# One transformer layer with two attention kinds and a 32-expert feed-forward

A Trainium2 kernel in Tile, and a series of changes to it. Each change is traced through the code, then its result is given.

The kernel computes attention and the first layer norm, routes 512 tokens to 32 experts and runs one expert per step of the loop over `s`. Each step's three weight matrices are loaded into six of the eight `ring` tiles, while `gather` fetches that expert's rows from `x1d` into the single `xg` slot and `load_x` transposes them. TensorE works through eight one-bank PSUM tiles of tag `b`; ScalarE and VectorE evacuate them, and pairs of experts, all but the last pair, are added to `acc` by one-hot matmuls in `Combine`. Experts with more rows than their capacity are finished by `overflow`, inside a conditional block before the last step, and the tail applies the second layer norm. Dependencies between tile accesses order the engines, and a tile of a one-slot tag waits until the previous holder's last reader is done.

## The inputs

The reference program's inputs, by name, type and shape:

~~~text
x: float32 [1, 512, 1024]
positions: int32 [1, 512]
w_in: float32 [1, 1024, 1952]
q_a_norm: float32 [1, 256]
w_q_b: float32 [1, 256, 768]
kv_a_norm: float32 [1, 128]
w_kv_b: float32 [1, 128, 1024]
w_o: float32 [1, 1024, 1024]
ln1_g: float32 [1, 1024]
ln1_b: float32 [1, 1024]
w_router: float32 [1, 1024, 32]
b_router: float32 [1, 32]
w_gate: float32 [1, 32, 1024, 1024]
b_gate: float32 [1, 32, 1024]
w_up: float32 [1, 32, 1024, 1024]
b_up: float32 [1, 32, 1024]
w_down: float32 [1, 32, 1024, 1024]
b_down: float32 [1, 32, 1024]
ln2_g: float32 [1, 1024]
ln2_b: float32 [1, 1024]
~~~

## The kernel

This version passes the check below. Parts that the changes do not touch are left out, as marked.

~~~python
import math
from contextlib import ExitStack
import numpy as np
import concourse.bass as bass
import concourse.tile as tile
from concourse import mybir
from concourse._compat import with_exitstack
F32 = mybir.dt.float32
F32R = mybir.dt.float32r
BF16 = mybir.dt.bfloat16
I32 = mybir.dt.int32
AF = mybir.ActivationFunctionType
ALU = mybir.AluOpType
AX = mybir.AxisListType
PSUM = bass.MemoryType.PSUM
DRAM = bass.MemoryType.DRAM
P = 128
T = 512
NT = T // P
D = 1024
KD = D // P
E = 32
FF = 1024
DN_ALPHA = 2.0 ** 0.25
NLARGE = 16
NFIX = 1
NEG = -1.0e30
NBMAX = 64
RANK_OF_STEP = [0, 1]
# ... lines 30 to 32 left out
LARGE = [r < NLARGE for r in RANK_OF_STEP]
_C = {}
def _const_array():
    cols = []
    def put(name, a):
        a = np.asarray(a, np.float32)
        off = sum(c.shape[1] for c in cols)
        _C[name] = (off, a.shape[1])
        cols.append(a)
    p = np.arange(P)
    put("ident", np.eye(P))
    put("iota", np.tile(np.arange(T)[None, :], (P, 1)))
    ia = (500000.0 ** (-np.arange(0, 32, 2) / 32.0)).astype(np.float32)
    ib = (500000.0 ** (-np.arange(0, 16, 2) / 16.0)).astype(np.float32)
    put("invrow", np.tile(np.concatenate([ia, ib])[None, :], (P, 1)))
# ... lines 48 to 55 left out
    put("keyrow", np.tile(key[None, :], (P, 1)))
# ... lines 57 to 64 left out
    put("seqrow", np.tile(seq[None, :], (P, 1)))
    put("iodup", np.tile(np.concatenate([np.arange(64)] * 2 + [np.arange(64, 96)] * 4)[None, :], (P, 1)))
    put("j64", np.tile((64.0 * np.arange(8))[None, :], (P, 1)))
    return np.ascontiguousarray(np.concatenate(cols, 1))
CONST = _const_array()
def _const_bf16():
    import ml_dtypes
    p = np.arange(P)
    a = np.concatenate([np.eye(P), np.where(p[None, :] <= p[:, None], 0.0, NEG), p[:, None] < p[None, :],
                        np.ones((P, P))], 1)
    return np.ascontiguousarray(a.astype(ml_dtypes.bfloat16))
CONSTB = _const_bf16()
@with_exitstack
def kernel_body(ctx: ExitStack, tc: tile.TileContext, a: dict, out: bass.AP, dbg=None):
    nc = tc.nc
    dbg = dbg or {}
    V, S, G, PE = nc.vector, nc.scalar, nc.gpsimd, nc.tensor
    cp = ctx.enter_context(tc.tile_pool(name="cp", bufs=1))
    ring = ctx.enter_context(tc.tile_pool(name="ring", bufs=8))
    dr = ctx.enter_context(tc.tile_pool(name="dr", bufs=1, space=DRAM))
    def rtile(name, dt=F32):
        return ring.tile([P, 4096], dt, tag="ring", name=name)
    NW = CONST.shape[1]
    x1d = dr.tile([T, D], F32, name="x1d")
    hxh, hxl = rtile("hxh", F32R), rtile("hxl", F32R)
    hq, hk, hwk, hwv, hat, hpt = (rtile(n) for n in ("hq", "hk", "hwk", "hwv", "hat", "hpt"))
    def k8(ap):
        return ap.rearrange("p (k t) -> p k t", k=KD)
# ... lines 93 to 101 left out
    cst = cp.tile([P, NW], F32, name="cst")
    def C(name):
        o, n = _C[name]
        return cst[:, o:o + n]
    post = cp.tile([P, NT], I32, name="post")
    gT = cp.tile([P, 3], F32, name="gT")
    cstb = cp.tile([P, 4, P], BF16, name="cstb")
    identb, cmaskb, ustrb, onesb = (cstb[:, i, :] for i in range(4))
    epst = cp.tile([P, 3], F32, name="epst")
    dumm = epst[:, 2:3]
    tokc = cp.tile([P, NT, 2], BF16, name="tokc")
# ... lines 113 to 130 left out
    pp = ctx.enter_context(tc.tile_pool(name="pp", bufs=8, space=PSUM))
    def bank(name):
        return pp.tile([P, 512], F32, tag="b", name=name)
    pE = tc.alloc_tile_pool(name="pE", bufs=1, side="right")
    qkT = pE.tile([P, 8, T], F32, name="qkT")
    vmo = pE.tile([P, NT, 512], F32, name="vmo")
    pB = tc.alloc_tile_pool(name="pB", bufs=1)
    def wsplit(src, n, name):
        h = pB.tile([P, 512], F32R, tag="wh", name="h" + name, bufs=3)
        l = pB.tile([P, 512], F32R, tag="wl", name="l" + name, bufs=3)
        S.copy(h[:, 0:n], src)
        V.tensor_tensor(l[:, 0:n], src, h[:, 0:n].bitcast(F32), ALU.subtract)
        return h, l
    def proj_k(ps, k, h, l, n, ts_=range(NT)):
        for t in ts_:
            o = ps[t][:, 0:n]
            tt = slice(t * P, (t + 1) * P)
            PE.matmul(o, xh[:, k, tt], h[:, 0:n], start=(k == 0), stop=False)
            PE.matmul(o, xh[:, k, tt], l[:, 0:n], start=False, stop=False)
            PE.matmul(o, xl[:, k, tt], h[:, 0:n], start=False, stop=(k == KD - 1))
    INV2PI = 1.0 / (2.0 * math.pi)
    MAGIC = 12582912.0
# ... lines 153 to 167 left out
    cs = pB.tile([P, 2, NT, 24], F32, name="cs")
    posf = pB.tile([P, NT], F32, name="posf")
    ang = pB.tile([P, NT, 24], F32, name="ang")
    nb0 = pB.tile([P, NT, 24], F32, name="nb0")
    sins = []
    def trig():
        V.tensor_copy(posf, post)
        V.tensor_tensor(ang, posf.unsqueeze(2).to_broadcast([P, NT, 24]),
                        C("invrow").unsqueeze(1).to_broadcast([P, NT, 24]), ALU.mult)
        yield from sincos(ang, nb0, cs[:, 1], cs[:, 0])
        V.tensor_scalar(angT, posb_i, C("invT"), None, ALU.mult)
        yield from sincos(angT, nbT, sinT, cosT)
    angT = hk[:, 512:1024]
    nbT = hk[:, 1024:1536]
    sinT = pB.tile([P, T], F32, name="sinT")
    cosT = pB.tile([P, T], F32, name="cosT")
# ... lines 184 to 194 left out
    class Proj:
        def __init__(self):
            self.pend = []
            self.spl = {}
            self.left = 3 * KD * 2
            self.steps = self.gen()
        def adv(self, n=1):
            for _ in range(n):
                next(self.steps, None)
        def split(self, g):
            if g >= 3 * KD or g in self.spl:
                return
            if g == 2 * KD:
                assert prep_done[0]
                nc.sync.dma_start(wV, a["wB"][2])
            w = (wQ, wK, wV)[g // KD]
            self.spl[g] = wsplit(w[:, g % KD, :], 512, f"s{g}")
# ... lines 212 to 234 left out
        def evac(self, ci, t, ps):
# ... lines 236 to 238 left out
            tok = pB.tile([P, 512], F32, tag="tok", name=f"tok{ci}_{t}", bufs=4)
            S.activation(tok, ps, AF.Copy, scale=0.125 if ci == 0 else 1.0)
            tv = tok.rearrange("p (h d) -> p h d", h=8)
            u = pB.tile([P, 8, 2, 8], F32, tag="ropu", name=f"ru{ci}_{t}")
            w_ = pB.tile([P, 8, 2, 8], F32, tag="ropw", name=f"rw{ci}_{t}")
# ... lines 244 to 251 left out
            def tr():
                pt = bank(f"ptok{ci}_{t}")
                for j in range(4):
                    PE.transpose(pt[:, j * P:(j + 1) * P], tok[:, j * P:(j + 1) * P], ident)
                V.tensor_copy(qkT[:, ci * 4:ci * 4 + 4, t * P:(t + 1) * P],
                              pt.rearrange("p (j q) -> p j q", j=4))
            self.pend.append(tr)
    pj = Proj()
    lat = pB.tile([P, NT, 416], F32, name="lat")
    latT = pB.tile([P, 3, T], F32, name="latT")
    junk = pB.tile([P, 256], BF16, name="junk")
    ss = pB.tile([P, 2, NT], F32, name="ss")
    kro = pB.tile([P, NT, 4, 32], F32, name="kro")
    krt = pB.tile([P, 4, NT, 16], F32, name="krt")
    SC_A = 1.0 / math.sqrt(96.0)
# ... lines 267 to 334 left out
    class Unit:
        count = 0
        def __init__(self, pr, i, pool):
            self.pr, self.i, self.pool = pr, i, pool
            self.n = (i + 1) * P
            self.un = Unit.count
            Unit.count += 1
            self.tg = f"{pr}_{i}"
        def scores(self):
# ... lines 344 to 357 left out
            nmrs = pool.tile([P, 4], F32, tag="nm", name="nm" + tg, bufs=3)
            self.nm, self.rs = nmrs[:, 0:2], nmrs[:, 2:4]
            self.pb = pb0 if self.un % 2 else pool.tile([P, 2, T], F32, tag="pb", name="pb" + tg)
# ... lines 361 to 365 left out
        def norm(self):
            n = self.n
            V.reciprocal(self.rs, self.rs)
            for s in range(2):
                V.tensor_scalar(self.pb[:, s, :n], self.pb[:, s, :n], self.rs[:, s:s + 1], None, ALU.mult)
        def trans(self):
            n, i = self.n, self.i
            self.PT = PTb[self.un % 2]
            for s in range(2):
                pt = bank(f"pt{self.tg}_{s}")
                for j in range(i + 1):
                    PE.transpose(pt[:, j * P:(j + 1) * P], self.pb[:, s, j * P:(j + 1) * P], ident)
                if s == 0:
                    V.tensor_copy(self.PT[:, s, 0:n], pt[:, 0:n])
                else:
                    S.copy(self.PT[:, s, 0:n], pt[:, 0:n])
        def av(self):
            pr, i = self.pr, self.i
            pv = bank("av" + self.tg)
            v, hh = (vml, pr) if pr < 4 else (vmo, pr - 4)
            for j in range(i + 1):
                for s in range(2):
                    c0 = (2 * hh + s) * 64
                    PE.matmul(pv[64 * s:64 * s + 64, 0:P], v[:, j, c0:c0 + 64],
                              self.PT[:, s, j * P:(j + 1) * P], start=(j == 0), stop=(j == i))
            S.copy(attnT[:, pr, i * P:(i + 1) * P], pv[:, 0:P])
            if pr >= 4:
                moba_av[i] += 1
    pipe = [None, None]
    def run_units(units, fill, flush=False):
        for u in units + ([None, None] if flush else []):
            p1, p2_ = pipe
# ... lines 398 to 433 left out
    def mix_to(n):
        while mix_pos[0] < n and mix_step():
            pass
    def bfill(u, w):
        if u.pr >= 4 or u.i == 3:
            pj.adv(100)
            while pj.pend:
                pj.pend.pop(0)()
            if u.pr >= 4 and w:
                mix_to(min(3, u.pr - 3))
        else:
            pj.adv(1)
    run_units([Unit(pr, i, pB) for pr, i in seqB], bfill)
    pB.release()
    accp = ctx.enter_context(tc.tile_pool(name="accp", bufs=1))
    acc = accp.tile([P, NT, D], F32, name="acc")
    RT = accp.tile([P, NT, 5, E], BF16, name="RT")
    PG = accp.tile([P, NT, 2 * E], F32, name="PG")
    TTr = accp.tile([P, T], F32R, name="TT")
    TT = TTr.bitcast(F32)
    psel = accp.tile([96, E], BF16, name="psel")
    ordi = accp.tile([1, E], I32, name="ordi")
    nbi = accp.tile([1, 1], I32, name="nbi")
    cnt = accp.tile([P, E + 1], F32, name="cnt")
    rank = accp.tile([P, 1], F32, name="rank")
    capc = accp.tile([P, 1], F32, name="capc")
    nbc = accp.tile([P, 1], F32, name="nbc")
    b3 = accp.tile([96, 2, FF], BF16, name="b3")
    br = accp.tile([P, E], F32, name="br")
    maskd = accp.tile([P, NT, 4, E], BF16, name="maskd")
    pg = accp.tile([P, NT, 4, E], F32, name="pg")
    p2 = tc.alloc_tile_pool(name="p2", bufs=1)
    lng = p2.tile([P, 2, D], F32, name="lng")
    wr = p2.tile([P, KD, E], F32, name="wr")
# ... lines 468 to 471 left out
    def load_acc(t):
        nc.sync.dma_start(acc[:, t, :], a["x"][t * P:(t + 1) * P, :])
# ... lines 474 to 479 left out
    def wload(src, e, name, nchunk=1):
        sv = src[e].rearrange("o (p k) f -> p (o k f)", p=P)
        ts = []
        for h in range(2):
            w = rtile(f"{name}{h}")
            n = 4096 // nchunk
            for c in range(nchunk):
                nc.sync.dma_start(w[:, n * c:n * c + n], sv[:, 4096 * h + n * c:4096 * h + n * c + n])
            ts.append(w.rearrange("p (k f) -> p k f", k=4))
        return ts
    e0 = bass.ds(0, 1)
    early = [wload(a["w_gate"], e0, "wg0"), wload(a["w_up"], e0, "wu0")]
    def bias_prep(i):
        bs = bst[i]
        S.copy(b3[:, i], bs)
        V.tensor_tensor(bs[32:64], bs[32:64], b3[32:64, i], ALU.subtract)
        V.tensor_tensor(bs[64:96], bs[64:96], b3[64:96, i], ALU.subtract)
        yield
        S.copy(b3[32:64, i], bs[32:64])
        S.copy(b3[64:96, i], bs[64:96])
        yield
        V.tensor_tensor(bs[64:96], bs[64:96], b3[64:96, i], ALU.subtract)
        S.copy(b3[64:96, i], bs[64:96])
        yield
    def layer_norm(z, dst, gb, t, pool):
        st = pool.tile([P, 2, 6], F32, tag="lnst", name=f"lnst{t}", bufs=2)
        mv = pool.tile([P, 2], F32, tag="lnmv", name=f"lnmv{t}", bufs=2)
        nb = pool.tile([P, 1], F32, tag="lnnb", name=f"lnnb{t}", bufs=2)
# ... lines 508 to 522 left out
    def gen_ln(t):
# ... lines 524 to 526 left out
        x1 = p2.tile([P, D], F32, tag="x1", name=f"x1_{t}")
# ... lines 528 to 531 left out
        x1T = p2.tile([P, KD, P], F32, tag="x1T", name=f"x1T{t}")
# ... lines 533 to 545 left out
        ls = p2.tile([P, P], F32, tag="ls", name=f"ls{t}")
# ... lines 547 to 551 left out
        lg = p2.tile([P, E], F32, tag="lg", name=f"lg{t}")
# ... lines 553 to 556 left out
        mx = p2.tile([P, 8], F32, tag="mx8", name=f"mx8{t}")
        mi = p2.tile([P, 8], mybir.dt.uint32, tag="mi8", name=f"mi8{t}")
        tv = p2.tile([P, 4], F32, tag="tv", name=f"tv{t}")
        tsn = p2.tile([P, 2], F32, tag="ts", name=f"ts{t}")
        ts, nv0 = tsn[:, 0:1], tsn[:, 1:2]
        mif = p2.tile([P, 4], F32, tag="mif", name=f"mif{t}")
        eq = p2.tile([P, 4, E], F32, tag="eq", name=f"eq{t}")
# ... lines 564 to 586 left out
    def chain(*gs):
        for g in gs:
            yield from g
# ... lines 590 to 624 left out
    p3 = ctx.enter_context(tc.tile_pool(name="p3", bufs=1))
    def ps_gu(name):
        return bank(name)
    def ps_tr(name):
        return bank(name).rearrange("p (a b) -> p a b", a=4)
    def ps_cb(name):
        return [bank(f"{name}c{c}") for c in range(2)]
    bd3 = p3.tile([96, D], F32R, name="bd3")
    Y = [p3.tile([P, 2, 512], F32R, name=f"Y{i}") for i in range(2)]
    Z = [p3.tile([P, 4, 256], F32R, name=f"Z{i}") for i in range(2)]
    ip = p3.tile([P, 2], F32, name="ip")
    iz = p3.tile([P, 4], F32, name="iz")
    Yo = [z_.rearrange("p a b -> p (a b)").rearrange("p (a b) -> p a b", a=2) for z_ in Z]
    ipo = iz[:, 0:2]
    def bdown_load():
        bds = []
        for h, tag in enumerate(("g512", "sg")):
            b = p3.tile([P, 512], F32, tag=tag, name=f"bds{h}")[0:96]
            for r in range(3):
                nc.sync.dma_start(b[32 * r:32 * r + 32], a["b_down"][:, 512 * h:512 * h + 512])
            bds.append(b)
        return bds
    def bdown_prep(bds):
        for h in range(2):
            hs = slice(512 * h, 512 * h + 512)
            S.copy(bd3[:, hs], bds[h])
            V.tensor_tensor(bd3[32:64, hs], bds[h][32:64], bd3[32:64, hs].bitcast(F32), ALU.subtract)
    def route_oh(n, posc, large):
        No = 256 if large else 128
        oh = p3.tile([P, NT, 256], BF16, tag="oh", name=f"oh{n}")
        V.tensor_tensor(oh[:, :, 0:No], C("iodup")[:, 0:No].unsqueeze(1).to_broadcast([P, NT, No]),
                        posc.to_broadcast([P, NT, No]), ALU.is_equal)
        return oh
    def route_tiles(n):
        xs = p3.tile([P, 2, 8], F32, tag="xs", name=f"xs{n}", bufs=3)
        ix = p3.tile([P, 2], F32, tag="ix", name=f"ix{n}", bufs=4)
        gt = p3.tile([P, 2], F32, tag="gt", name=f"gt{n}", bufs=4)
        ii = p3.tile([96, 1], I32, tag="ii", name=f"ii{n}", bufs=3)
        return xs, ix, gt, ii
    def route_mm(px, oh, rhs_t, large, n):
        for c in range(2 if large else 1):
            for t in range(NT):
                PE.matmul(px[:, 8 * c:8 * c + n], oh[:, t, 128 * c:128 * c + 128], rhs_t(t),
                          start=(t == 0), stop=(t == NT - 1))
    def gather(n, ii, ix, large):
        Cn = 96 if large else 64
        V.tensor_copy(ii[0:64], ix[0:64, 0:1])
        if large:
            V.tensor_copy(ii[64:96], ix[64:96, 1:2])
        xg = p3.tile([96, D], F32, tag="xg", name=f"xg{n}")
        G.indirect_dma_start(out=xg[0:Cn], out_offset=None, in_=x1d,
                             in_offset=bass.IndirectOffsetOnAxis(ap=ii[0:Cn], axis=0))
        return xg
    def route(n, oh, rhs_t, large):
        px = ps_tr(f"px{n}").rearrange("p a b -> p (a b)")
        route_mm(px, oh, rhs_t, large, 5)
        nx = 2 if large else 1
        xs, ix, gt, ii = route_tiles(n)
        V.tensor_copy(xs[:, 0:nx, 0:5], px[:, 0:16].rearrange("p (a b) -> p a b", a=2)[:, 0:nx, 0:5])
        V.tensor_tensor(ix[:, 0:nx], xs[:, 0:nx, 0], xs[:, 0:nx, 1], ALU.add)
        V.tensor_reduce(gt[:, 0:nx], xs[:, 0:nx, 2:5], AX.X, ALU.add)
        return gather(n, ii, ix, large), ix, gt
    def load_x(n, xg, large):
        Cn = 96 if large else 64
        xgT = p3.tile([P, KD, 96], F32, tag="xgT", name=f"xgT{n}", bufs=2)
        xv = xg.rearrange("n (p k) -> n k p", k=KD)
        for h in range(2):
            pt = ps_tr(f"pxg{n}{h}")
            for j in range(4):
                PE.transpose(pt[:, j, 0:Cn], xv[0:Cn, 4 * h + j, :], ident[0:Cn, 0:Cn])
            S.copy(xgT[:, 4 * h:4 * h + 4, 0:Cn], pt[:, :, 0:Cn])
        return xgT
    def mat64(ps, xt, w, sel, brow, rot=0, ks=range(KD)):
        for k in ks:
            for c in range(2):
                hf = c ^ rot
                PE.matmul(ps[64 * c:64 * c + 64, :], xt[:, k, 0:64], w[k // 4][:, k % 4, hf * 512:(hf + 1) * 512],
                          start=(k == 0), stop=(k == KD - 1 and brow is None))
        if brow is not None and ks[-1] == KD - 1:
            for c in range(2):
                PE.matmul(ps[64 * c:64 * c + 64, :], sel.to_broadcast([96, 64]), brow[:, c * 512:(c + 1) * 512],
                          start=False, stop=True)
    def mat32(o, xt, w, sel, brow, ks=range(KD)):
        for k in ks:
            for c in range(4):
                PE.matmul(o[32 * c:32 * c + 32, :], xt[:, k, 64:96], w[k // 4][:, k % 4, c * 256:(c + 1) * 256],
                          start=(k == 0), stop=False)
        if ks[-1] == KD - 1:
            for c in range(4):
                PE.matmul(o[32 * c:32 * c + 32, :], sel.to_broadcast([96, 32]), brow[:, c * 256:(c + 1) * 256],
                          start=False, stop=True)
    def matd32(ps, ht, wd, lam):
        for k in range(KD):
            for c in range(4):
                q = (c - lam) % 4
                PE.matmul(ps[32 * c:32 * c + 32, 0:256], ht[:, k, :], wd[k // 4][:, k % 4, q * 256:(q + 1) * 256],
                          start=(k == 0), stop=(k == KD - 1))
    def swi_g1(n, pgt, N):
        g = p3.tile([P, N], F32, tag=f"g{N}", name=f"g{n}")
        sg = p3.tile([P, 512], F32, tag="sg", name=f"sg{n}")[:, 0:N]
        V.tensor_scalar(g, pgt, 7.0, None, ALU.min)
        S.activation(sg, g, AF.Sigmoid, scale=1.702)
        return g, sg
    def swi_g2(g, sg):
        V.tensor_tensor(g, g, sg, ALU.mult)
    def swi_u(n, g, pup, N):
        u = p3.tile([P, 512], F32, tag="sg", name=f"u{n}") if N == 512 else \
            p3.tile([P, N], F32, tag=f"u{N}", name=f"u{n}")
        V.tensor_scalar(u, pup, 7.0, -7.0, ALU.min, ALU.max)
        V.scalar_tensor_tensor(u, u, 1.0, g, ALU.add, ALU.mult)
        return u
    class Combine:
        def __init__(self, pair, grp, t, first):
            self.pair, self.grp, self.t, self.first = pair, grp, t, first
        def prep(self):
            ts_ = slice(self.t * P, (self.t + 1) * P)
            self.ohp = p3.tile([P, 2, P], F32R, tag="ohp", name=f"ohp{self.pair}_{self.t}")
            for c in range(2):
                V.tensor_scalar(self.ohp[:, c, :], iota[:, ts_], ip[:, c:c + 1], None, ALU.is_equal)
            if self.grp is not None:
                self.ohz = p3.tile([P, 4, P], F32R, tag="ohz", name=f"ohz{self.pair}_{self.t}")
                for q in range(4):
                    V.tensor_scalar(self.ohz[:, q, :], iota[:, ts_], iz[:, q:q + 1], None, ALU.is_equal)
        def mm(self):
            ts_ = slice(self.t * P, (self.t + 1) * P)
            self.cb = cb = ps_cb(f"cb{self.pair}_{self.t}")
            if self.first:
                for c in range(2):
                    PE.matmul(cb[c], TTr[0:96, ts_], bd3[:, c * 512:(c + 1) * 512], start=True, stop=False)
            for c in range(2):
                for pi in range(2):
                    PE.matmul(cb[c], self.ohp[:, c, :], Y[pi][:, c, :],
                              start=(not self.first and pi == 0), stop=(self.grp is None and pi == 1))
            if self.grp is not None:
                for q in range(4):
                    for pi in range(2):
                        PE.matmul(cb[q // 2][:, (q % 2) * 256:(q % 2 + 1) * 256], self.ohz[:, q, :],
                                  Z[pi][:, q, :], start=False, stop=(pi == 1 and q % 2 == 1))
        def add(self):
            for c in range(2):
                av = acc[:, self.t, c * 512:(c + 1) * 512]
                V.tensor_tensor(av, av, self.cb[c], ALU.add)
    def combine_single(n, t):
        cb = ps_cb(f"cs{n}_{t}")
        ts_ = slice(t * P, (t + 1) * P)
        ohp = p3.tile([P, 2, P], F32R, tag="ohp", name=f"ohs{n}_{t}", bufs=1)
        for c in range(2):
            V.tensor_scalar(ohp[:, c, :], iota[:, ts_], ipo[:, c:c + 1], None, ALU.is_equal)
        for c in range(2):
            r = slice(64 * c, 64 * c + 64)
            for pi in range(2):
                PE.matmul(cb[c], ohp[r, c, :], Yo[pi][r, c, :], start=(pi == 0), stop=(pi == 1))
        for c in range(2):
            av = acc[:, t, c * 512:(c + 1) * 512]
            V.tensor_tensor(av, av, cb[c], ALU.add)
    def emit_y(pd, ix, gt, par, Yt, ipt):
        for c in range(2):
            r = slice(64 * c, 64 * c + 64)
            hf = c ^ par
            S.activation(Yt[0][r, hf, :], pd[r], AF.Copy, scale=gt[r, 0:1])
            V.scalar_tensor_tensor(Yt[1][r, hf, :], pd[r], gt[r, 0:1], Yt[0][r, hf, :].bitcast(F32),
                                   ALU.mult, ALU.subtract)
            V.tensor_copy(ipt[r, hf:hf + 1], ix[r, 0:1])
    def transpose_h(n, h):
        hT = p3.tile([P, KD, 64], F32, tag="hT", name=f"hT{n}")
        pt = ps_tr(f"pht{n}")
        for j in range(4):
            PE.transpose(pt[:, j, :], h[:, j * P:(j + 1) * P], ident)
        S.copy(hT.rearrange("p (c j) n -> p c j n", c=2), pt.rearrange("p j (c n) -> p c j n", c=2))
        return hT
    nop2 = lambda: None
    def step_small(n, par, xt, sel, wg, wu, wd, ix, gt, cbs, pre=nop2, mid=nop2):
        if cbs:
            cbs[0].prep()
        pre()
        pg_ = ps_gu(f"pg{n}")
        mat64(pg_, xt, wg, sel, b3[:, 0, :])
        g, sg = swi_g1(n, pg_, 512)
        mid()
        if cbs:
            cbs[0].mm()
            cbs[1].prep()
            cbs[0].add()
            cbs[1].mm()
        swi_g2(g, sg)
        if cbs:
            cbs[2].prep()
            cbs[1].add()
        pu_ = ps_gu(f"pu{n}")
        mat64(pu_, xt, wu, sel, b3[:, 1, :])
        h = swi_u(n, g, pu_, 512)
        if cbs:
            cbs[2].mm()
            cbs[3].prep()
        hT = transpose_h(n, h)
        if cbs:
            cbs[2].add()
            cbs[3].mm()
            cbs[3].add()
        pd = ps_gu(f"pd{n}")
        mat64(pd, hT, wd, None, None, par)
        emit_y(pd, ix, gt, par, Y, ip)
    def step_large(n, par, lam, xt, sel, wg, wu, wd, ix, gt, pre, mid, mid2):
        pre()
        pg_ = ps_gu(f"pg{n}")
        pgz = ps_gu(f"pgz{n}")
        mat64(pg_, xt, wg, sel, b3[:, 0, :], ks=range(0, 4))
        mat32(pgz[:, 0:256], xt, wg, sel, b3[:, 0, :], range(0, 4))
        mat64(pg_, xt, wg, sel, b3[:, 0, :], ks=range(4, KD))
        g, sg = swi_g1(n, pg_, 512)
        mat32(pgz[:, 0:256], xt, wg, sel, b3[:, 0, :], range(4, KD))
        swi_g2(g, sg)
        mid()
        gz, sgz = swi_g1(f"z{n}", pgz[:, 0:256], 256)
        pu_ = ps_gu(f"pu{n}")
        mat64(pu_, xt, wu, sel, b3[:, 1, :])
        swi_g2(gz, sgz)
        h = swi_u(n, g, pu_, 512)
        puz = ps_gu(f"puz{n}")
        mat32(puz[:, 0:256], xt, wu, sel, b3[:, 1, :], range(0, 4))
        hT = transpose_h(n, h)
        mat32(puz[:, 0:256], xt, wu, sel, b3[:, 1, :], range(4, KD))
        mid2()
        h32 = swi_u(f"z{n}", gz, puz[:, 0:256], 256)
        pd = ps_gu(f"pd{n}")
        mat64(pd, hT, wd, None, None, par, range(0, 5))
        hT3 = p3.tile([P, KD, 32], F32, tag="hT3", name=f"hT3{n}")
        pt = ps_tr(f"pht3{n}")
        for j in range(2):
            PE.transpose(pt[:, j, :], h32[:, j * P:(j + 1) * P], ident)
        S.copy(hT3.rearrange("p (q j) n -> p q j n", j=2),
               pt[:, 0:2, :].rearrange("p j (q n) -> p q j n", n=32))
        mat64(pd, hT, wd, None, None, par, range(5, KD))
        emit_y(pd, ix, gt, par, Y, ip)
        pd2 = ps_gu(f"pd2{n}")
        matd32(pd2, hT3, wd, lam)
        for c in range(4):
            r = slice(32 * c, 32 * c + 32)
            q = (c - lam) % 4
            S.activation(Z[0][r, q, :], pd2[r, 0:256], AF.Copy, scale=gt[r, 1:2])
            V.scalar_tensor_tensor(Z[1][r, q, :], pd2[r, 0:256], gt[r, 1:2], Z[0][r, q, :].bitcast(F32),
                                   ALU.mult, ALU.subtract)
            V.tensor_copy(iz[r, q:q + 1], ix[r, 1:2])
    def ov_mat(ps, xt, src, es, sel, brow):
        sv = src[es].rearrange("o (p k) f -> p (o k f)", p=P)
        w = [outb.rearrange("p (k f) -> p k f", k=4)] * 2
        for h in range(2):
            nc.sync.dma_start(outb, sv[:, 4096 * h:4096 * h + 4096])
            mat64(ps, xt, w, sel, brow, ks=range(4 * h, 4 * h + 4))
    def overflow(nv):
        tbd = dr.tile([NBMAX, P, 10], F32, name="tbd")
# ... lines 876 to 895 left out
        V.tensor_copy(tb[0:96, :, 8], ind[0:96])
        V.tensor_scalar(t2, bi, cum, 64.0, ALU.subtract, ALU.mult)
        V.tensor_scalar(t2, t2, capc, None, ALU.add)
        V.tensor_tensor(t2, t2, ind, ALU.mult)
        ps = ps_tr("ovs").rearrange("p a b -> p (a b)")
        PE.matmul(ps[:, 0:NBMAX], on, t2[0:32], start=True, stop=True)
        st_ = ob[:, 1600:1600 + NBMAX]
        V.tensor_copy(st_, ps[:, 0:NBMAX])
        V.tensor_scalar(t2, ind, C("eid"), None, ALU.mult)
        pe_ = ps_tr("ove").rearrange("p a b -> p (a b)")
        PE.matmul(pe_[:, 0:NBMAX], on, t2[0:32], start=True, stop=True)
        V.tensor_copy(tb[:, :, 9], pe_[:, 0:NBMAX])
        for t in range(NT):
            pa = ps_gu(f"ova{t}")
            PE.matmul(pa[:, 0:NBMAX], TT[96:128, t * P:(t + 1) * P], ind[96:128], start=True, stop=True)
            V.tensor_tensor(tb[:, :, t], pa[:, 0:NBMAX], st_, ALU.subtract)
            for r in (0, 64):
                pb_ = ps_gu(f"ovb{t}{r}")
                PE.matmul(pb_[:, 0:NBMAX], TT[r:r + 32, t * P:(t + 1) * P], ind[r:r + 32], start=True, stop=True)
                if r == 0:
                    V.tensor_copy(tb[:, :, 4 + t], pb_[:, 0:NBMAX])
                else:
                    V.tensor_tensor(tb[:, :, 4 + t], tb[:, :, 4 + t], pb_[:, 0:NBMAX], ALU.add)
        nc.sync.dma_start(tbd.rearrange("b p f -> p b f"), tb)
        with tc.For_i(0, nv, 1) as i:
            row = p3.tile([P, 10], F32, name="ovrow")
            nc.sync.dma_start(row, tbd[bass.ds(i, 1)].rearrange("o p f -> p (o f)"))
            ei = p3.tile([1, 1], I32, name="ovei")
            V.tensor_copy(ei, row[0:1, 9:10])
            e = nc.sync.value_load(ei, min_val=0, max_val=E - 1)
            es = bass.ds(e, 1)
            sel = p3.tile([96, 1], BF16, name="ovsel")
            V.tensor_copy(sel, row[0:96, 8:9])
            rt = p3.tile([P, NT, 5], BF16, name="ovrt")
            gr_ = p3.tile([P, NT], F32, name="ovgr")
            V.tensor_copy(rt[:, :, 0], RT[:, :, 0, 0])
            V.tensor_copy(rt[:, :, 1], RT[:, :, 1, 0])
            V.tensor_copy(rt[:, :, 2], row[:, 4:8])
            V.tensor_tensor(gr_, row[:, 4:8], rt[:, :, 2], ALU.subtract)
            V.tensor_copy(rt[:, :, 3], gr_)
            V.tensor_tensor(gr_, gr_, rt[:, :, 3], ALU.subtract)
            V.tensor_copy(rt[:, :, 4], gr_)
            xg, ix, gt = route(100, route_oh(100, row[:, 0:NT].unsqueeze(2), False), lambda t: rt[:, t, :], False)
            xt = load_x(100, xg, False)
            pg_ = ps_gu("ovpg")
            ov_mat(pg_, xt, a["w_gate"], es, sel, b3[:, 0, :])
            g, sg = swi_g1(100, pg_, 512)
            swi_g2(g, sg)
            pu_ = ps_gu("ovpu")
            ov_mat(pu_, xt, a["w_up"], es, sel, b3[:, 1, :])
            hT = transpose_h(100, swi_u(100, g, pu_, 512))
            pd = ps_gu("ovpd")
            ov_mat(pd, hT, a["w_down"], es, None, None)
            emit_y(pd, ix, gt, 0, Yo, ipo)
            for t in range(NT):
                combine_single(100, t)
    def lstep(s):
        e = nc.sync.value_load(ordi[0:1, s:s + 1], min_val=0, max_val=E - 1)
        es = bass.ds(e, 1)
        return (wload(a["w_gate"], es, f"wg{s}"), wload(a["w_up"], es, f"wu{s}"),
                wload(a["w_down"], es, f"wd{s}", 2 if s == E - 1 else 1))
    def roh(s):
        return route_oh(s, PG[:, :, s:s + 1], LARGE[s])
    def rstep(s, oh):
        return route(s, oh, lambda t: RT[:, t, :, s], LARGE[s])
    lam_of, nl = {}, 0
    for s in range(E):
# ... lines 963 to 965 left out
    px0 = bank("px0")
    route_mm(px0, oh0, lambda t: tokc[:, t, :], True, 2)
    xs0, ix0, gt0, ii0 = route_tiles(0)
    V.tensor_reduce(ix0, px0[:, 0:16].rearrange("p (a b) -> p a b", a=2)[:, :, 0:2], AX.X, ALU.add)
    xg0 = gather(0, ii0, ix0, True)
    bds = bdown_load()
    scr = p3.tile([P, 256], F32, tag="u256", name="scr")
    scr_off = [0]
    def sct(n, rows=P):
        o = scr_off[0]
        scr_off[0] += n
        return scr[0:rows, o:o + n]
# ... lines 978 to 996 left out
    pcol = sct(E, E)
    V.tensor_scalar(pcol, C("seqrow")[0:E], rank[0:E], None, ALU.is_equal)
    po = bank("po")
    PE.matmul(po[0:1, 0:E], C("eid")[0:E, :], pcol, start=True, stop=True)
    V.tensor_scalar(psel, C("seqrow")[0:96], rank[0:96], None, ALU.is_equal)
    V.tensor_scalar(pbk, C("seqblk"), rank, None, ALU.is_equal)
    V.tensor_copy(ordi, po[0:1, 0:E])
    V.tensor_tensor(TTr[64:96], ptt[64:96], TT[64:96], ALU.subtract)
    xts = {0: load_x(0, xg0, True)}
    ppg = bank("ppg").rearrange("p (t c) -> p t c", t=NT)[:, :, 0:2 * E]
    for t in range(NT):
        PE.matmul(ppg[:, t, :], TT[:, t * P:(t + 1) * P], pbk, start=True, stop=True)
    V.tensor_copy(PG, ppg)
    gs = PG[:, :, E:2 * E]
    gr = p3.tile([P, NT, E], F32, tag="g256", name="gr")
    V.tensor_copy(RT[:, :, 2, :], gs)
    V.tensor_tensor(gr, gs, RT[:, :, 2, :], ALU.subtract)
    V.tensor_copy(RT[:, :, 3, :], gr)
    V.tensor_tensor(gr, gr, RT[:, :, 3, :], ALU.subtract)
    V.tensor_copy(RT[:, :, 4, :], gr)
    bdown_prep(bds)
    oh1 = roh(1)
    def late_prep():
        pxg = bank("pxg0")
        route_mm(pxg, oh0, lambda t: RT[:, t, 2:5, 0], True, 3)
        V.tensor_reduce(gt0, pxg[:, 0:16].rearrange("p (a b) -> p a b", a=2)[:, :, 0:3], AX.X, ALU.add)
        V.tensor_scalar(capc, rank, float(NLARGE), 32.0, ALU.is_lt, ALU.mult)
        V.tensor_scalar(capc, capc, 64.0, None, ALU.add)
        ov = sct(1)
        V.tensor_tensor(ov, cnt[:, E:E + 1], capc, ALU.subtract)
        nbj = sct(8)
        V.tensor_scalar(nbj, C("j64"), ov, None, ALU.is_lt)
        V.tensor_reduce(nbc, nbj, AX.X, ALU.add)
        nbb = sct(1, E).bitcast(BF16)[:, 0:1]
        V.tensor_copy(nbb, nbc[0:E])
        pn = bank("pn")
        PE.matmul(pn[0:1, 0:1], nbb, onesb[0:E, 0:1], start=True, stop=True)
        V.tensor_copy(nbi, pn[0:1, 0:1])
    routed = {0: (xg0, ix0, gt0)}
    weights = {0: early}
    queue = []
    grp_ready = []
    ohs = {}
    def tail_setup():
        nc.sync.dma_start(gb2[:, 0, :], a["ln2_g"].partition_broadcast(P))
        nc.sync.dma_start(gb2[:, 1, :], a["ln2_b"].partition_broadcast(P))
    for s in range(E):
        if s + 1 < E:
            weights[s + 1] = lstep(s + 1)
        if s == E - 1:
            tailbuf, outb = rtile("tailbuf"), rtile("outb")
            gb2 = tailbuf[:, 0:2048].rearrange("p (a d) -> p a d", a=2)
            tail_setup()
            nv = nc.values_load(nbi[0:1, 0:1], min_val=0, max_val=NBMAX)
            with tc.If(nv > 0):
                overflow(nv)
        wg, wu, wd = weights.pop(s)
        xg, ix, gt = routed.pop(s)
        def ld(s=s):
            if s + 1 < E:
                xts[s + 1] = load_x(s + 1, routed[s + 1][0], LARGE[s + 1])
            if s + 2 < E:
                routed[s + 2] = rstep(s + 2, ohs.pop(s + 2))
        def oh_(s=s):
            if s + 2 < E:
                ohs[s + 2] = roh(s + 2)
        lam = lam_of.get(s)
        args = (xts.pop(s), psel[:, s:s + 1], wg, wu, wd, ix, gt)
        if s == 0:
            def mid0():
                routed[1] = rstep(1, oh1)
                oh_()
                late_prep()
            step_large(s, 0, 0, *args, nop2, mid0, ld)
        elif lam is None:
            step_small(s, s % 2, *args, queue, oh_, ld)
            queue = []
        else:
            assert not queue
            step_large(s, s % 2, lam % 4, *args, oh_, ld, nop2)
        if lam is not None and (lam % 4 == 3 or lam == NLARGE - 1):
            grp_ready.append(lam // 4)
        if s % 2 == 1:
            g_ = grp_ready.pop(0) if grp_ready else None
            queue = [Combine(s // 2, g_, t, s == 1) for t in range(NT)]
        if "step" in dbg and s + 1 == dbg["step"]:
            break
    assert all(q_.grp is None for q_ in queue)
    pz = {}
    def acc_to_psum(t):
        pz[t] = ps_cb(f"cbz{t}")
        for c in range(2):
            PE.matmul(pz[t][c], ident, acc[:, t, c * 512:(c + 1) * 512], start=True, stop=False)
    def finish(t):
        q_ = queue[t]
        for c in range(2):
            for pi in range(2):
                PE.matmul(pz[t][c], q_.ohp[:, c, :], Y[pi][:, c, :], start=False, stop=(pi == 1))
    def ln2(t):
        z = pz[t]
        st = p3.tile([P, 2, 6], F32, tag="lnst", name=f"lnst2{t}", bufs=2)
        mv = p3.tile([P, 2], F32, tag="lnmv", name=f"lnmv2{t}", bufs=2)
        nb = p3.tile([P, 2], F32, tag="lnnb", name=f"lnnb2{t}", bufs=2)
        o = outb[:, t * D:(t + 1) * D]
        for h in range(2):
            V.bn_stats(st[:, h, :], z[h])
        V.bn_aggr(mv, st)
        S.activation(nb[:, 0:1], mv[:, 1:2], AF.Sqrt, scale=1.0, bias=epst[:, 1:2])
        V.reciprocal(nb[:, 0:1], nb[:, 0:1])
        V.tensor_scalar(nb[:, 1:2], mv[:, 0:1], nb[:, 0:1], -1.0, ALU.mult, ALU.mult)
        return z, nb, o
    def ln2_apply(t, z, nb, o):
        for h in range(2):
            hs = slice(512 * h, 512 * h + 512)
            S.activation(o[:, hs], z[h], AF.Identity, scale=nb[:, 0:1], bias=nb[:, 1:2])
            G.tensor_tensor(o[:, hs], o[:, hs], gb2[:, 0, hs], ALU.mult)
            V.tensor_tensor(o[:, hs], o[:, hs], gb2[:, 1, hs], ALU.add)
            nc.sync.dma_start(out[t * P:(t + 1) * P, hs], o[:, hs])
    if "step" in dbg:
        return
    S.activation(dumm, epst[:, 0:1], AF.Sqrt)
    queue[0].prep()
    acc_to_psum(0)
    acc_to_psum(1)
    prev = None
    for t in range(NT):
        finish(t)
        if t + 2 < NT:
            acc_to_psum(t + 2)
        if t + 1 < NT:
            queue[t + 1].prep()
        cur = (t,) + ln2(t)
        if prev is not None:
            ln2_apply(*prev)
        prev = cur
    ln2_apply(*prev)
def host_arrays(x, positions, w_in, q_a_norm, w_q_b, kv_a_norm, w_kv_b, w_o, ln1_g, ln1_b,
                w_router, b_router, w_gate, b_gate, w_up, b_up, w_down, b_down, ln2_g, ln2_b):
    f = np.ascontiguousarray
    x2 = np.asarray(x)[0]
    wi = np.asarray(w_in)[0].reshape(KD, P, 1952).transpose(1, 0, 2)
    wq = np.asarray(w_q_b)[0].reshape(2, P, 8, 96).transpose(1, 0, 2, 3)
    rope = wq[..., 64:]
    wqb = np.concatenate([wq[..., :64], rope, rope[..., 16:], rope[..., :16]], -1).reshape(P, 2, 1024)
    wkv = np.asarray(w_kv_b)[0].reshape(P, 8, 128)
    wkvb = np.concatenate([wkv[..., :64].reshape(P, 512), wkv[..., 64:].reshape(P, 512)], -1)
    pos = np.asarray(positions)[0]
    return {
        "x": f(x2),
        "xT": f(x2.T.reshape(KD, P, T).transpose(1, 0, 2)),
        "positions": f(pos[None, :]),
        "pos_tok": f(pos.reshape(NT, P).T),
        "consts": CONST,
        "constb": CONSTB.reshape(P, 4, P),
        "wA": f(wi[:, :, 0:416]),
        "wB": f(np.stack([wi[:, :, 416 + 512 * i:416 + 512 * (i + 1)] for i in range(3)])),
        "gT": f(np.concatenate([np.asarray(q_a_norm)[0].reshape(2, P).T, np.asarray(kv_a_norm)[0].reshape(1, P).T], 1)),
        "wqb": f(wqb),
        "wkvb": f(wkvb),
        "w_o": f(np.asarray(w_o)[0].reshape(KD, P, D).transpose(1, 0, 2).reshape(P, KD * D)),
        "ln1_g": f(np.asarray(ln1_g)), "ln1_b": f(np.asarray(ln1_b)),
        "ln2_g": f(np.asarray(ln2_g)), "ln2_b": f(np.asarray(ln2_b)),
        "w_router": f(np.asarray(w_router)[0].reshape(KD, P, E).transpose(1, 0, 2)),
        "b_router": f(np.asarray(b_router)),
        "w_gate": f(np.asarray(w_gate)[0]), "b_gate": f(np.asarray(b_gate)[0]),
        "w_up": f(np.asarray(w_up)[0]), "b_up": f(np.asarray(b_up)[0]),
        "w_down": f(np.asarray(w_down)[0].reshape(E, KD, P, D).transpose(0, 2, 1, 3).reshape(E, FF, D)),
        "b_down": f(np.asarray(b_down)[0]),
    }
def kernel(**inputs):
# ... lines 1167 to 1169 left out
    arrs = host_arrays(**{k: np.asarray(v) for k, v in inputs.items()})
    nc = _bacc.Bacc("TRN2", target_bir_lowering=False, num_devices=1)
    aps = {k: nc.dram_tensor(k, v.shape, mybir.dt.from_np(v.dtype), kind="ExternalInput").ap()
           for k, v in arrs.items()}
    o = nc.dram_tensor("out_0_dram", (T, D), F32, kind="ExternalOutput").ap()
# ... lines 1175 to 1179 left out
~~~

## The check

Each version is built for the chip and then run in the instruction-level simulator with its race detector on. The run must end, and the outputs must be finite and agree with the reference within bounds. A version can fail by a data race (a PSUM bank conflict among them), a semaphore race, a deadlock, NaN or inf, wrong values, a read of memory that it has not written, or a refusal by the build. The simulator fills memory that was never written with NaN and refuses most reads of bytes that still belong to an earlier tile. Tile gives a tile its slot at its first write; tiles of one tag take their slots in the order in which the code first writes them, while other ready work may be reordered; a deadlock over slots is found when the kernel is built.

## Change 1, to the kernel above

This one passes the check and is taken as given; later changes start from it.

~~~diff
--- before.py
+++ after.py
@@ -1032,6 +1032,103 @@
         pn = bank("pn")
         PE.matmul(pn[0:1, 0:1], nbb, onesb[0:E, 0:1], start=True, stop=True)
         V.tensor_copy(nbi, pn[0:1, 0:1])
+    def emit_last(pd, ix, gt, par, Yl):
+        for c in range(2):
+            r = slice(64 * c, 64 * c + 64)
+            hf = c ^ par
+            if c and par:
+                V.tensor_scalar(Yl[r, hf, :], pd[r], gt[r, 0:1], None, ALU.mult)
+            else:
+                S.activation(Yl[r, hf, :], pd[r], AF.Copy, scale=gt[r, 0:1])
+    def step_last(Yl, xt, sel, wg, wu, wd, ix, gt):
+        n = E - 1
+        ohl = [p3.tile([P, 2, P], F32, tag="ohp", name="ohl0")]
+        ohl += [ohl_[:, 2 * i:2 * i + 2, :] for ohl_ in
+                (p3.tile([P, 4, P], F32, tag="ohz", name="ohl1"),) for i in range(2)]
+        ohl.append(p3.tile([P, 2, P], F32, tag="u256", name="ohl3"))
+        for c in range(2):
+            r = slice(64 * c, 64 * c + 64)
+            V.tensor_copy(ip[r, 1 - c:2 - c], ix[r, 0:1])
+        pg_ = ps_gu(f"pg{n}")
+        mat64(pg_, xt, wg, sel, b3[:, 0, :])
+        g, sg = swi_g1(n, pg_, 512)
+        S.activation(dumm, epst[:, 0:1], AF.Sqrt)
+        for t in range(NT):
+            for c in range(2):
+                V.tensor_scalar(ohl[t][:, c, :], iota[:, t * P:(t + 1) * P], ip[:, c:c + 1], None, ALU.is_equal)
+        swi_g2(g, sg)
+        pu_ = ps_gu(f"pu{n}")
+        mat64(pu_, xt, wu, sel, b3[:, 1, :])
+        h = swi_u(n, g, pu_, 512)
+        pz = {}
+        def acc_to_psum(t):
+            pz[t] = ps_cb(f"cbz{t}")
+            for c in range(2):
+                PE.matmul(pz[t][c], ident, acc[:, t, c * 512:(c + 1) * 512], start=True, stop=False)
+        def finish(t):
+            for c in range(2):
+                PE.matmul(pz[t][c], ohl[t][:, c, :], Yl[:, c, :], start=False, stop=True)
+        acc_to_psum(0)
+        hT = transpose_h(n, h)
+        acc_to_psum(1)
+        acc_to_psum(2)
+        pd = ps_gu(f"pd{n}")
+        mat64(pd, hT, wd, None, None, 1)
+        emit_last(pd, ix, gt, 1, Yl)
+        mvs, post_ = {}, []
+        def stats(t):
+            st = p3.tile([P, 2, 6], F32, tag="lnst", name=f"lnst2{t}", bufs=2)
+            mv = p3.tile([P, 2], F32, tag="lnmv", name=f"lnmv2{t}", bufs=2)
+            nb = p3.tile([P, 2], F32, tag="lnnb", name=f"lnnb2{t}", bufs=2)
+            for hh in range(2):
+                V.bn_stats(st[:, hh, :], pz[t][hh])
+            V.bn_aggr(mv, st)
+            S.activation(nb[:, 0:1], mv[:, 1:2], AF.Sqrt, scale=1.0, bias=epst[:, 1:2])
+            mvs[t] = mv, nb
+        def apply(t):
+            mv, nb = mvs[t]
+            z = pz[t]
+            V.reciprocal(nb[:, 0:1], nb[:, 0:1])
+            if modes[t] != "AA":
+                V.scalar_tensor_tensor(nb[:, 1:2], mv[:, 0:1], -1.0, nb[:, 0:1], ALU.mult, ALU.mult)
+            for hh in range(2):
+                hs = slice(512 * hh, 512 * hh + 512)
+                o = outb[:, t * D + 512 * hh:t * D + 512 * hh + 512]
+                gg, bb = gb2[:, 0, hs], gb2[:, 1, hs]
+                ov = out[t * P:(t + 1) * P, hs]
+                if modes[t][hh] == "A":
+                    V.scalar_tensor_tensor(o, z[hh], mv[:, 0:1], gg, ALU.subtract, ALU.mult)
+                    V.scalar_tensor_tensor(o, o, nb[:, 0:1], bb, ALU.mult, ALU.add)
+                    nc.sync.dma_start(ov, o)
+                    continue
+                S.activation(o, z[hh], AF.Identity, scale=nb[:, 0:1], bias=nb[:, 1:2])
+                G.tensor_tensor(o, o, gg, ALU.mult)
+                if modes[t][hh] == "C":
+                    G.tensor_tensor(o, o, bb, ALU.add)
+                    nc.sync.dma_start(ov, o)
+                else:
+                    def add(o=o, bb=bb, ov=ov):
+                        V.tensor_tensor(o, o, bb, ALU.add)
+                        nc.sync.dma_start(ov, o)
+                    post_.append(add)
+        modes = ("CB", "CB", "AB", "AA")
+        finish(0)
+        finish(1)
+        acc_to_psum(3)
+        finish(2)
+        finish(3)
+        stats(0)
+        stats(1)
+        apply(0)
+        stats(2)
+        apply(1)
+        while post_:
+            post_.pop(0)()
+        stats(3)
+        apply(2)
+        while post_:
+            post_.pop(0)()
+        apply(3)
     routed = {0: (xg0, ix0, gt0)}
     weights = {0: early}
     queue = []
~~~

## Change 2, on top of change 1

~~~diff
--- before.py
+++ after.py
@@ -793,19 +793,19 @@
         S.copy(hT.rearrange("p (c j) n -> p c j n", c=2), pt.rearrange("p j (c n) -> p c j n", c=2))
         return hT
     nop2 = lambda: None
-    def step_small(n, par, xt, sel, wg, wu, wd, ix, gt, cbs, pre=nop2, mid=nop2):
+    def step_small(n, par, xt, sel, wg, wu, wd, ix, gt, cbs, pre=nop2, mid=nop2, last=False):
         if cbs:
             cbs[0].prep()
         pre()
         pg_ = ps_gu(f"pg{n}")
         mat64(pg_, xt, wg, sel, b3[:, 0, :])
         g, sg = swi_g1(n, pg_, 512)
-        mid()
         if cbs:
             cbs[0].mm()
             cbs[1].prep()
             cbs[0].add()
             cbs[1].mm()
+        mid()
         swi_g2(g, sg)
         if cbs:
             cbs[2].prep()
@@ -823,7 +823,14 @@
             cbs[3].add()
         pd = ps_gu(f"pd{n}")
         mat64(pd, hT, wd, None, None, par)
-        emit_y(pd, ix, gt, par, Y, ip)
+        if last:
+            Yl = p3.tile([P, 2, 512], F32, tag="xg", name="Yl")
+            emit_last(pd, ix, gt, par, Yl)
+            for c in range(2):
+                V.tensor_copy(ip[64 * c:64 * c + 64, c:c + 1], ix[64 * c:64 * c + 64, 0:1])
+            return Yl
+        else:
+            emit_y(pd, ix, gt, par, Y, ip)
     def step_large(n, par, lam, xt, sel, wg, wu, wd, ix, gt, pre, mid, mid2):
         pre()
         pg_ = ps_gu(f"pg{n}")
@@ -1165,8 +1172,10 @@
                 oh_()
                 late_prep()
             step_large(s, 0, 0, *args, nop2, mid0, ld)
+        elif s == E - 1:
+            step_last(Yl, *args)
         elif lam is None:
-            step_small(s, s % 2, *args, queue, oh_, ld)
+            Yl = step_small(s, s % 2, *args, queue, oh_, ld, s == E - 2)
             queue = []
         else:
             assert not queue
@@ -1178,55 +1187,8 @@
             queue = [Combine(s // 2, g_, t, s == 1) for t in range(NT)]
         if "step" in dbg and s + 1 == dbg["step"]:
             break
-    assert all(q_.grp is None for q_ in queue)
-    pz = {}
-    def acc_to_psum(t):
-        pz[t] = ps_cb(f"cbz{t}")
-        for c in range(2):
-            PE.matmul(pz[t][c], ident, acc[:, t, c * 512:(c + 1) * 512], start=True, stop=False)
-    def finish(t):
-        q_ = queue[t]
-        for c in range(2):
-            for pi in range(2):
-                PE.matmul(pz[t][c], q_.ohp[:, c, :], Y[pi][:, c, :], start=False, stop=(pi == 1))
-    def ln2(t):
-        z = pz[t]
-        st = p3.tile([P, 2, 6], F32, tag="lnst", name=f"lnst2{t}", bufs=2)
-        mv = p3.tile([P, 2], F32, tag="lnmv", name=f"lnmv2{t}", bufs=2)
-        nb = p3.tile([P, 2], F32, tag="lnnb", name=f"lnnb2{t}", bufs=2)
-        o = outb[:, t * D:(t + 1) * D]
-        for h in range(2):
-            V.bn_stats(st[:, h, :], z[h])
-        V.bn_aggr(mv, st)
-        S.activation(nb[:, 0:1], mv[:, 1:2], AF.Sqrt, scale=1.0, bias=epst[:, 1:2])
-        V.reciprocal(nb[:, 0:1], nb[:, 0:1])
-        V.tensor_scalar(nb[:, 1:2], mv[:, 0:1], nb[:, 0:1], -1.0, ALU.mult, ALU.mult)
-        return z, nb, o
-    def ln2_apply(t, z, nb, o):
-        for h in range(2):
-            hs = slice(512 * h, 512 * h + 512)
-            S.activation(o[:, hs], z[h], AF.Identity, scale=nb[:, 0:1], bias=nb[:, 1:2])
-            G.tensor_tensor(o[:, hs], o[:, hs], gb2[:, 0, hs], ALU.mult)
-            V.tensor_tensor(o[:, hs], o[:, hs], gb2[:, 1, hs], ALU.add)
-            nc.sync.dma_start(out[t * P:(t + 1) * P, hs], o[:, hs])
     if "step" in dbg:
         return
-    S.activation(dumm, epst[:, 0:1], AF.Sqrt)
-    queue[0].prep()
-    acc_to_psum(0)
-    acc_to_psum(1)
-    prev = None
-    for t in range(NT):
-        finish(t)
-        if t + 2 < NT:
-            acc_to_psum(t + 2)
-        if t + 1 < NT:
-            queue[t + 1].prep()
-        cur = (t,) + ln2(t)
-        if prev is not None:
-            ln2_apply(*prev)
-        prev = cur
-    ln2_apply(*prev)
 def host_arrays(x, positions, w_in, q_a_norm, w_q_b, kv_a_norm, w_kv_b, w_o, ln1_g, ln1_b,
                 w_router, b_router, w_gate, b_gate, w_up, b_up, w_down, b_down, ln2_g, ln2_b):
     f = np.ascontiguousarray
~~~

The change calls `step_last` for the final expert, keeps the last pair's scaled rows in `Yl` under tag `xg`, moves `mid()` in `step_small`, and deletes the old tail. Two things are to be checked: whether each tile of tag `xg`, those of `overflow` included, can get its slot when first written, and whether `Yl` and `ip` are completely written before `finish` and the `ohl` comparisons read them.

Pool `p3` has `bufs=1`, so tag `xg` has one slot. At `s == E - 3`, `ld` gathers the rows of step `E - 1` into it; at `E - 2`, `ld` transposes them out in `load_x`, and with `s + 2` equal to 32 no gather follows. `emit_last` then writes `Yl` into the freed slot, and the last reader of `Yl` is `finish(3)` in `step_last`. In between, `overflow(nv)` is traced under `tc.If(nv > 0)`, where `route(100, ...)` makes `gather` write another `xg` tile.

The block is scheduled as one unit, whatever `nv` will be, and needs that slot: one slot, held by `Yl`. `Yl` leaves after `finish(3)`, which accumulates onto `pz[3]`; `acc_to_psum(3)` fills `pz[3]` from `acc`; `combine_single` writes that `acc` inside the waiting block. The circle is closed.

For the second place, step `E - 2` writes `Yl[0:64, 0]` and `Yl[64:128, 1]`, and `step_last` the other two quarters; `ip` is filled likewise before its comparisons. That place holds, but the slot is never granted.

Verdict: it deadlocks.

Result: the version deadlocked.

~~~text
DeadlockException: Deadlock detected!
Tile xg100_9689 (needed by I-9578, BassTileConditionalBlock from kernel.py::1155) is waiting for a slot of tag 'xg' of pool 'p3' (bufs=1); all of that tag's slots are held by Yl_9555.
If the tiles on a line above must be live at the same time, raise bufs= for their tag or give some of them another tag.
  line 1234, in kernel: with _tile.TileContext(nc) as tc:
~~~

## Change 3, on top of change 1

~~~diff
--- before.py
+++ after.py
@@ -666,16 +666,17 @@
             for t in range(NT):
                 PE.matmul(px[:, 8 * c:8 * c + n], oh[:, t, 128 * c:128 * c + 128], rhs_t(t),
                           start=(t == 0), stop=(t == NT - 1))
-    def gather(n, ii, ix, large):
+    def gather(n, ii, ix, large, xg=None):
         Cn = 96 if large else 64
         V.tensor_copy(ii[0:64], ix[0:64, 0:1])
         if large:
             V.tensor_copy(ii[64:96], ix[64:96, 1:2])
-        xg = p3.tile([96, D], F32, tag="xg", name=f"xg{n}")
+        if xg is None:
+            xg = p3.tile([P, D], F32, tag="xg", name=f"xg{n}")
         G.indirect_dma_start(out=xg[0:Cn], out_offset=None, in_=x1d,
                              in_offset=bass.IndirectOffsetOnAxis(ap=ii[0:Cn], axis=0))
         return xg
-    def route(n, oh, rhs_t, large):
+    def route(n, oh, rhs_t, large, dst=None):
         px = ps_tr(f"px{n}").rearrange("p a b -> p (a b)")
         route_mm(px, oh, rhs_t, large, 5)
         nx = 2 if large else 1
@@ -683,7 +684,7 @@
         V.tensor_copy(xs[:, 0:nx, 0:5], px[:, 0:16].rearrange("p (a b) -> p a b", a=2)[:, 0:nx, 0:5])
         V.tensor_tensor(ix[:, 0:nx], xs[:, 0:nx, 0], xs[:, 0:nx, 1], ALU.add)
         V.tensor_reduce(gt[:, 0:nx], xs[:, 0:nx, 2:5], AX.X, ALU.add)
-        return gather(n, ii, ix, large), ix, gt
+        return gather(n, ii, ix, large, dst), ix, gt
     def load_x(n, xg, large):
         Cn = 96 if large else 64
         xgT = p3.tile([P, KD, 96], F32, tag="xgT", name=f"xgT{n}", bufs=2)
@@ -793,19 +794,19 @@
         S.copy(hT.rearrange("p (c j) n -> p c j n", c=2), pt.rearrange("p j (c n) -> p c j n", c=2))
         return hT
     nop2 = lambda: None
-    def step_small(n, par, xt, sel, wg, wu, wd, ix, gt, cbs, pre=nop2, mid=nop2):
+    def step_small(n, par, xt, sel, wg, wu, wd, ix, gt, cbs, pre=nop2, mid=nop2, last=False):
         if cbs:
             cbs[0].prep()
         pre()
         pg_ = ps_gu(f"pg{n}")
         mat64(pg_, xt, wg, sel, b3[:, 0, :])
         g, sg = swi_g1(n, pg_, 512)
-        mid()
         if cbs:
             cbs[0].mm()
             cbs[1].prep()
             cbs[0].add()
             cbs[1].mm()
+        mid()
         swi_g2(g, sg)
         if cbs:
             cbs[2].prep()
@@ -823,7 +824,14 @@
             cbs[3].add()
         pd = ps_gu(f"pd{n}")
         mat64(pd, hT, wd, None, None, par)
-        emit_y(pd, ix, gt, par, Y, ip)
+        if last:
+            Yl = p3.tile([P, 2, 512], F32, tag="xg", name="Yl")
+            emit_last(pd, ix, gt, par, Yl)
+            for c in range(2):
+                V.tensor_copy(ip[64 * c:64 * c + 64, c:c + 1], ix[64 * c:64 * c + 64, 0:1])
+            return Yl
+        else:
+            emit_y(pd, ix, gt, par, Y, ip)
     def step_large(n, par, lam, xt, sel, wg, wu, wd, ix, gt, pre, mid, mid2):
         pre()
         pg_ = ps_gu(f"pg{n}")
@@ -935,7 +943,8 @@
             V.tensor_copy(rt[:, :, 3], gr_)
             V.tensor_tensor(gr_, gr_, rt[:, :, 3], ALU.subtract)
             V.tensor_copy(rt[:, :, 4], gr_)
-            xg, ix, gt = route(100, route_oh(100, row[:, 0:NT].unsqueeze(2), False), lambda t: rt[:, t, :], False)
+            xg, ix, gt = route(100, route_oh(100, row[:, 0:NT].unsqueeze(2), False), lambda t: rt[:, t, :], False,
+                               ob[:, 0:D])
             xt = load_x(100, xg, False)
             pg_ = ps_gu("ovpg")
             ov_mat(pg_, xt, a["w_gate"], es, sel, b3[:, 0, :])
@@ -1165,8 +1174,10 @@
                 oh_()
                 late_prep()
             step_large(s, 0, 0, *args, nop2, mid0, ld)
+        elif s == E - 1:
+            step_last(Yl, *args)
         elif lam is None:
-            step_small(s, s % 2, *args, queue, oh_, ld)
+            Yl = step_small(s, s % 2, *args, queue, oh_, ld, s == E - 2)
             queue = []
         else:
             assert not queue
@@ -1178,55 +1189,8 @@
             queue = [Combine(s // 2, g_, t, s == 1) for t in range(NT)]
         if "step" in dbg and s + 1 == dbg["step"]:
             break
-    assert all(q_.grp is None for q_ in queue)
-    pz = {}
-    def acc_to_psum(t):
-        pz[t] = ps_cb(f"cbz{t}")
-        for c in range(2):
-            PE.matmul(pz[t][c], ident, acc[:, t, c * 512:(c + 1) * 512], start=True, stop=False)
-    def finish(t):
-        q_ = queue[t]
-        for c in range(2):
-            for pi in range(2):
-                PE.matmul(pz[t][c], q_.ohp[:, c, :], Y[pi][:, c, :], start=False, stop=(pi == 1))
-    def ln2(t):
-        z = pz[t]
-        st = p3.tile([P, 2, 6], F32, tag="lnst", name=f"lnst2{t}", bufs=2)
-        mv = p3.tile([P, 2], F32, tag="lnmv", name=f"lnmv2{t}", bufs=2)
-        nb = p3.tile([P, 2], F32, tag="lnnb", name=f"lnnb2{t}", bufs=2)
-        o = outb[:, t * D:(t + 1) * D]
-        for h in range(2):
-            V.bn_stats(st[:, h, :], z[h])
-        V.bn_aggr(mv, st)
-        S.activation(nb[:, 0:1], mv[:, 1:2], AF.Sqrt, scale=1.0, bias=epst[:, 1:2])
-        V.reciprocal(nb[:, 0:1], nb[:, 0:1])
-        V.tensor_scalar(nb[:, 1:2], mv[:, 0:1], nb[:, 0:1], -1.0, ALU.mult, ALU.mult)
-        return z, nb, o
-    def ln2_apply(t, z, nb, o):
-        for h in range(2):
-            hs = slice(512 * h, 512 * h + 512)
-            S.activation(o[:, hs], z[h], AF.Identity, scale=nb[:, 0:1], bias=nb[:, 1:2])
-            G.tensor_tensor(o[:, hs], o[:, hs], gb2[:, 0, hs], ALU.mult)
-            V.tensor_tensor(o[:, hs], o[:, hs], gb2[:, 1, hs], ALU.add)
-            nc.sync.dma_start(out[t * P:(t + 1) * P, hs], o[:, hs])
     if "step" in dbg:
         return
-    S.activation(dumm, epst[:, 0:1], AF.Sqrt)
-    queue[0].prep()
-    acc_to_psum(0)
-    acc_to_psum(1)
-    prev = None
-    for t in range(NT):
-        finish(t)
-        if t + 2 < NT:
-            acc_to_psum(t + 2)
-        if t + 1 < NT:
-            queue[t + 1].prep()
-        cur = (t,) + ln2(t)
-        if prev is not None:
-            ln2_apply(*prev)
-        prev = cur
-    ln2_apply(*prev)
 def host_arrays(x, positions, w_in, q_a_norm, w_q_b, kv_a_norm, w_kv_b, w_o, ln1_g, ln1_b,
                 w_router, b_router, w_gate, b_gate, w_up, b_up, w_down, b_down, ln2_g, ln2_b):
     f = np.ascontiguousarray
~~~

The change runs the final expert through `step_last` with `Yl` under tag `xg`, gathers `overflow` rows into `ob[:, 0:D]`, moves `mid()`, and removes the old tail. Two things are to be checked: whether `Yl` keeps its slot and contents from step `E - 2` through `finish`, and whether nothing still needed lies in `ob[:, 0:D]` when `indirect_dma_start` writes there.

Step 29 leaves four `Combine` objects in `queue`, and the `else` branch has `assert not queue`, so step 30 runs `step_small` with `last` true. Its `ld` traces `load_x(31, ...)` before `Yl`, and `s + 2 < E` is false, so `Yl` takes the one `xg` slot after those transposes. The gather in `overflow` passes `dst`, so `if xg is None` creates no tile and `Yl` stays until `finish(3)`. Step 30 writes `Yl[0:64, 0]` and `Yl[64:128, 1]`; parity 1 writes the other two quarters, and `ip` gets the matching four pieces. `Yl` is kept and complete. The banks suffice too: across the moved `mid()` only the two banks of `cbs[1]` await a later reader, `cbs[1].add()`, and in `step_last` `pd` is read before `acc_to_psum(3)`, which makes 6 + 2 = 8.

In `overflow`, `st_`, at `ob[:, 1600:1600 + NBMAX]`, is consumed into `tb`, and `tb` is copied to `tbd` before `tc.For_i`. No trip reads `st_`, `tb`, `t2` or `ind`; it takes its routing values from `row`, loaded from `tbd`, and from `RT`, and its biases from `b3`. Dependency tracking puts the gather behind those setup reads, and `load_x` follows it directly, before `ov_mat` refills `outb`. Nothing needed is lost.

Verdict: it passes the check.

Result: the version passed the check.

## Change 4, on top of change 1

~~~diff
--- before.py
+++ after.py
@@ -666,16 +666,17 @@
             for t in range(NT):
                 PE.matmul(px[:, 8 * c:8 * c + n], oh[:, t, 128 * c:128 * c + 128], rhs_t(t),
                           start=(t == 0), stop=(t == NT - 1))
-    def gather(n, ii, ix, large):
+    def gather(n, ii, ix, large, xg=None):
         Cn = 96 if large else 64
         V.tensor_copy(ii[0:64], ix[0:64, 0:1])
         if large:
             V.tensor_copy(ii[64:96], ix[64:96, 1:2])
-        xg = p3.tile([96, D], F32, tag="xg", name=f"xg{n}")
+        if xg is None:
+            xg = p3.tile([P, D], F32, tag="xg", name=f"xg{n}")
         G.indirect_dma_start(out=xg[0:Cn], out_offset=None, in_=x1d,
                              in_offset=bass.IndirectOffsetOnAxis(ap=ii[0:Cn], axis=0))
         return xg
-    def route(n, oh, rhs_t, large):
+    def route(n, oh, rhs_t, large, dst=None):
         px = ps_tr(f"px{n}").rearrange("p a b -> p (a b)")
         route_mm(px, oh, rhs_t, large, 5)
         nx = 2 if large else 1
@@ -683,7 +684,7 @@
         V.tensor_copy(xs[:, 0:nx, 0:5], px[:, 0:16].rearrange("p (a b) -> p a b", a=2)[:, 0:nx, 0:5])
         V.tensor_tensor(ix[:, 0:nx], xs[:, 0:nx, 0], xs[:, 0:nx, 1], ALU.add)
         V.tensor_reduce(gt[:, 0:nx], xs[:, 0:nx, 2:5], AX.X, ALU.add)
-        return gather(n, ii, ix, large), ix, gt
+        return gather(n, ii, ix, large, dst), ix, gt
     def load_x(n, xg, large):
         Cn = 96 if large else 64
         xgT = p3.tile([P, KD, 96], F32, tag="xgT", name=f"xgT{n}", bufs=2)
@@ -793,19 +794,19 @@
         S.copy(hT.rearrange("p (c j) n -> p c j n", c=2), pt.rearrange("p j (c n) -> p c j n", c=2))
         return hT
     nop2 = lambda: None
-    def step_small(n, par, xt, sel, wg, wu, wd, ix, gt, cbs, pre=nop2, mid=nop2):
+    def step_small(n, par, xt, sel, wg, wu, wd, ix, gt, cbs, pre=nop2, mid=nop2, last=False):
         if cbs:
             cbs[0].prep()
         pre()
         pg_ = ps_gu(f"pg{n}")
         mat64(pg_, xt, wg, sel, b3[:, 0, :])
         g, sg = swi_g1(n, pg_, 512)
-        mid()
         if cbs:
             cbs[0].mm()
             cbs[1].prep()
             cbs[0].add()
             cbs[1].mm()
+        mid()
         swi_g2(g, sg)
         if cbs:
             cbs[2].prep()
@@ -823,7 +824,14 @@
             cbs[3].add()
         pd = ps_gu(f"pd{n}")
         mat64(pd, hT, wd, None, None, par)
-        emit_y(pd, ix, gt, par, Y, ip)
+        if last:
+            Yl = p3.tile([P, 2, 512], F32, tag="xg", name="Yl")
+            emit_last(pd, ix, gt, par, Yl)
+            for c in range(2):
+                V.tensor_copy(ip[64 * c:64 * c + 64, c:c + 1], ix[64 * c:64 * c + 64, 0:1])
+            return Yl
+        else:
+            emit_y(pd, ix, gt, par, Y, ip)
     def step_large(n, par, lam, xt, sel, wg, wu, wd, ix, gt, pre, mid, mid2):
         pre()
         pg_ = ps_gu(f"pg{n}")
@@ -935,7 +943,8 @@
             V.tensor_copy(rt[:, :, 3], gr_)
             V.tensor_tensor(gr_, gr_, rt[:, :, 3], ALU.subtract)
             V.tensor_copy(rt[:, :, 4], gr_)
-            xg, ix, gt = route(100, route_oh(100, row[:, 0:NT].unsqueeze(2), False), lambda t: rt[:, t, :], False)
+            xg, ix, gt = route(100, route_oh(100, row[:, 0:NT].unsqueeze(2), False), lambda t: rt[:, t, :], False,
+                               ob[:, 0:D])
             xt = load_x(100, xg, False)
             pg_ = ps_gu("ovpg")
             ov_mat(pg_, xt, a["w_gate"], es, sel, b3[:, 0, :])
~~~

The change lets `gather` take a destination, sends the `overflow` gather to `ob[:, 0:D]`, enlarges the `xg` tile, moves `mid()` after `cbs[1].mm()`, and adds a `last` branch to `step_small`. Two things are to be checked: whether `ob[:, 0:D]` holds the gathered rows until `load_x` has read them, and whether the PSUM banks and `xg` slot can be granted in the order that the moved `mid()` gives.

In `overflow`, `route` ends with `gather(n, ii, ix, large, dst)`, which writes `ob[0:64, 0:D]` because `Cn` is 64, and returns `ob[:, 0:D]`. The next statement is `load_x(100, xg, False)`, whose eight transposes read the same 64 rows into PSUM. The first `ov_mat` comes after them and loads weights into `outb`, a `ring` tile other than `tailbuf`, in which `ob` lies, so it does not overlap these rows. The rows survive until they are read.

In `step_small` the banks are now first written as `pg_`, two of `cbs[0]`, two of `cbs[1]`, two in `load_x` and one in `rstep`: 1 + 2 + 2 + 2 + 1 = 8, all that tag `b` has. The ninth, `pu_`, can take the bank of `pg_`, read in `swi_g1`. Across `mid()` only the two banks of `cbs[1]` await a later reader, `cbs[1].add()`, which stands before `pu_`. In `ld`, `load_x(s + 1, ...)` reads the one `xg` tile before `rstep` writes the next. The call leaves `last` false, so `Yl` never competes. Every slot is granted.

Verdict: it passes the check.

Result: the version passed the check.
